# Attention unit loop: rebalanced ScalarE stream work and earlier VectorE score and coefficient steps

A Trainium2 kernel in raw Bass, reviewed for correctness before it was run.

## The reference

~~~python
import jax, jax.numpy as jnp
from jax import lax
import numpy as np
D_MODEL = 1024
BATCH = 1
SEQ = 256
DEPTH = 2
N_MEM = 256
EPS = 1e-6
NEG = -1e30
NSA_HEAD_DIM = 64
NSA_HEADS = (D_MODEL // 2) // NSA_HEAD_DIM
NSA_KV_GROUPS = 2
NSA_Q_WIDTH = NSA_HEADS * NSA_HEAD_DIM
NSA_KV_WIDTH = NSA_KV_GROUPS * NSA_HEAD_DIM
L_CMP = 32
D_CMP = 16
CMP_HIDDEN = 2 * NSA_HEAD_DIM
L_SLC = 64
N_SLC_SEL = 16
WINDOW = 512
Q_BLOCK = 128
FORCE_BONUS = 1.0e3
SGU_WIDTH = D_MODEL // 4
SGU_GROUPS = 4
SGU_CHUNK = 128
POOL_WIDTH = D_MODEL // 4
POOL_WINDOWS = (2, 4, 8, 16)
N_BRANCH = 3
IN_SPLITS = (NSA_Q_WIDTH, 6 * NSA_KV_WIDTH, 3 * NSA_HEADS, 2 * SGU_WIDTH, POOL_WIDTH, N_BRANCH * D_MODEL)
IN_WIDTH = NSA_Q_WIDTH + 6 * NSA_KV_WIDTH + 3 * NSA_HEADS + 2 * SGU_WIDTH + POOL_WIDTH + N_BRANCH * D_MODEL
XA_HEADS = 4
XA_HEAD_DIM = 128
XA_WIDTH = XA_HEADS * XA_HEAD_DIM
PEER_HEADS = 8
PEER_KEYS = 128
PEER_EXPERTS = PEER_KEYS * PEER_KEYS
PEER_QDIM = 128
PEER_TOPK = 16
PEER_BLOCK = 128
kernel_name = "hybrid_nsa_sgu_pool_peer_block"
def rms_norm(x, g):
    xf = x.astype(jnp.float32)
    y = xf * lax.rsqrt(jnp.mean(xf * xf, axis=-1, keepdims=True) + EPS)
    return (y * g).astype(x.dtype)
def layer_norm(x, g, b):
    xf = x.astype(jnp.float32)
    mu = jnp.mean(xf, axis=-1, keepdims=True)
    var = jnp.mean(jnp.square(xf - mu), axis=-1, keepdims=True)
    return ((xf - mu) * lax.rsqrt(var + EPS) * g + b).astype(x.dtype)
def masked_softmax(s, mask):
    s = jnp.where(mask, s.astype(jnp.float32), NEG)
    e = jnp.exp(s - jnp.max(s, axis=-1, keepdims=True)) * mask
    return e / jnp.maximum(jnp.sum(e, axis=-1, keepdims=True), 1e-30)
def nsa_attention(q, kv, gate_logits, q_norm, k_norm, cmp_pe, cmp_w1, cmp_w2):
    B, S, H, dk = q.shape
    G = NSA_KV_GROUPS
    R = H // G
    scale = dk ** -0.5
    q = rms_norm(q, q_norm)
    n_cmp = (S - L_CMP) // D_CMP + 1
    cmp_idx = np.arange(n_cmp)[:, None] * D_CMP + np.arange(L_CMP)[None, :]
    kv_raw = jnp.moveaxis(kv[:, :, 0:2], 2, 0)
    blocks = kv_raw[:, :, cmp_idx] + cmp_pe[:, None, None, :, None, :]
    hid = jax.nn.gelu(jnp.einsum('cbnlgd,clde->cbnge', blocks, cmp_w1))
    comp = jnp.einsum('cbnge,ced->cbngd', hid, cmp_w2)
    k_c = rms_norm(comp[0], k_norm[0])
    v_c = comp[1]
    cmp_end = jnp.asarray(np.arange(n_cmp) * D_CMP + L_CMP - 1)
    n_slc = S // L_SLC
    n_sel = min(N_SLC_SEL, n_slc)
    c0 = np.arange(n_cmp)[:, None] * D_CMP
    s0 = np.arange(n_slc)[None, :] * L_SLC
    overlap = np.minimum(c0 + L_CMP, s0 + L_SLC) - np.maximum(c0, s0)
    cmp_to_slc = jnp.asarray(np.maximum(overlap, 0) / D_CMP, dtype=jnp.float32)
    k_s = rms_norm(kv[:, :, 2], k_norm[1]).reshape(B, n_slc, L_SLC, G, dk).transpose(0, 3, 1, 2, 4)
    v_s = kv[:, :, 3].reshape(B, n_slc, L_SLC, G, dk).transpose(0, 3, 1, 2, 4)
    pad = ((0, 0), (WINDOW, 0), (0, 0), (0, 0))
    k_w = jnp.pad(rms_norm(kv[:, :, 4], k_norm[2]), pad)
    v_w = jnp.pad(kv[:, :, 5], pad)
    n_qb = S // Q_BLOCK
    q_blocks = q.reshape(B, n_qb, Q_BLOCK, G, R, dk).transpose(1, 0, 2, 3, 4, 5)
    g_blocks = jax.nn.sigmoid(gate_logits.astype(jnp.float32)).reshape(B, n_qb, Q_BLOCK, G, R, 3)
    g_blocks = g_blocks.transpose(1, 0, 2, 3, 4, 5)
    gather = jax.vmap(jax.vmap(lambda kb, i: kb[i]))
    def block(args):
        qb, qblk, gblk = args
        t = qb * Q_BLOCK + jnp.arange(Q_BLOCK)
        s = jnp.einsum('bqgrd,bngd->bgrqn', qblk, k_c) * scale
        p_c = masked_softmax(s, cmp_end[None, :] <= t[:, None])
        o_c = jnp.einsum('bgrqn,bngd->bqgrd', p_c.astype(v_c.dtype), v_c)
        imp = jnp.einsum('bgqn,nj->bgqj', jnp.sum(p_c, axis=2), cmp_to_slc)
        cur = t // L_SLC
        j = jnp.arange(n_slc)[None, :]
        forced = (j == 0) | (j == cur[:, None]) | (j == cur[:, None] - 1)
        sel_score = jnp.where(j <= cur[:, None], imp + FORCE_BONUS * forced, NEG)
        top_val, top_idx = lax.top_k(sel_score, n_sel)
        k_sel = gather(k_s, top_idx)
        v_sel = gather(v_s, top_idx)
        pos = top_idx[..., None] * L_SLC + jnp.arange(L_SLC)
        mask_s = (top_val[..., None] > 0.5 * NEG) & (pos <= t[:, None, None])
        s = jnp.einsum('bqgrd,bgqnld->bgrqnl', qblk, k_sel) * scale
        p_s = masked_softmax(s.reshape(B, G, R, Q_BLOCK, n_sel * L_SLC),
                             mask_s.reshape(B, G, 1, Q_BLOCK, n_sel * L_SLC)).reshape(s.shape)
        o_s = jnp.einsum('bgrqnl,bgqnld->bqgrd', p_s.astype(v_sel.dtype), v_sel)
        k_win = lax.dynamic_slice_in_dim(k_w, qb * Q_BLOCK, WINDOW + Q_BLOCK, axis=1)
        v_win = lax.dynamic_slice_in_dim(v_w, qb * Q_BLOCK, WINDOW + Q_BLOCK, axis=1)
        kpos = qb * Q_BLOCK - WINDOW + jnp.arange(WINDOW + Q_BLOCK)
        delta = t[:, None] - kpos[None, :]
        mask_w = (delta >= 0) & (delta < WINDOW) & (kpos[None, :] >= 0)
        s = jnp.einsum('bqgrd,bkgd->bgrqk', qblk, k_win) * scale
        p_w = masked_softmax(s, mask_w)
        o_w = jnp.einsum('bgrqk,bkgd->bqgrd', p_w.astype(v_win.dtype), v_win)
        o = (gblk[..., 0:1] * o_c + gblk[..., 1:2] * o_s + gblk[..., 2:3] * o_w)
        return o.astype(qblk.dtype)
    out = lax.map(block, (jnp.arange(n_qb), q_blocks, g_blocks))
    return out.transpose(1, 0, 2, 3, 4, 5).reshape(B, S, H * dk)
def spatial_gating(zg, ln_g, ln_b, w_s, b_s):
    B, S, _ = zg.shape
    zg = jax.nn.gelu(zg)
    u, v = jnp.split(zg, 2, axis=-1)
    v = layer_norm(v, ln_g, ln_b)
    n_ch = S // SGU_CHUNK
    v = v.reshape(B, n_ch, SGU_CHUNK, SGU_GROUPS, SGU_WIDTH // SGU_GROUPS)
    w = w_s * jnp.tril(jnp.ones((SGU_CHUNK, SGU_CHUNK), w_s.dtype))
    mixed = jnp.einsum('gts,bnsgc->bntgc', w, v) + b_s.T[:, :, None]
    return u * mixed.reshape(B, S, SGU_WIDTH)
def multiscale_pool(p, w_pool, scale):
    B, S, C = p.shape
    cg = C // len(POOL_WINDOWS)
    pf = p.astype(jnp.float32)
    csum = jnp.cumsum(pf, axis=1)
    csum_pad = jnp.pad(csum, ((0, 0), (1, 0), (0, 0)))
    pos = jnp.arange(S)
    outs = []
    for gi, w in enumerate(POOL_WINDOWS):
        sl = slice(gi * cg, (gi + 1) * cg)
        lower = jnp.pad(csum_pad[:, :S - w + 1, sl], ((0, 0), (w - 1, 0), (0, 0)))
        count = jnp.minimum(pos + 1, w).astype(jnp.float32)[None, :, None]
        outs.append((csum[:, :, sl] - lower) / count - pf[:, :, sl])
    d = jnp.stack(outs, axis=2)
    y = jnp.einsum('bsgc,gcd->bsgd', d, w_pool.astype(jnp.float32)).reshape(B, S, C) * scale
    return y.astype(p.dtype)
def memory_xattn(h, mem_h, wq, wk, wv, q_norm, k_norm, wo):
    B, S, _ = h.shape
    M = mem_h.shape[1]
    q = rms_norm((h @ wq).reshape(B, S, XA_HEADS, XA_HEAD_DIM), q_norm)
    k = rms_norm((mem_h @ wk).reshape(B, M, XA_HEADS, XA_HEAD_DIM), k_norm)
    v = (mem_h @ wv).reshape(B, M, XA_HEADS, XA_HEAD_DIM)
    s = jnp.einsum('bshd,bmhd->bhsm', q, k).astype(jnp.float32) * (XA_HEAD_DIM ** -0.5)
    p = jax.nn.softmax(s, axis=-1)
    o = jnp.einsum('bhsm,bmhd->bshd', p.astype(v.dtype), v).reshape(B, S, XA_WIDTH)
    return o @ wo
def peer_ffn(h, wq, keys1, keys2, u_tab, v_tab):
    B, S, D = h.shape
    half = PEER_QDIM // 2
    tokens = h.reshape(-1, PEER_BLOCK, D)
    def step(ht):
        T = ht.shape[0]
        q = (ht @ wq).reshape(T, PEER_HEADS, 2, half)
        s1 = jnp.einsum('thd,kd->thk', q[:, :, 0], keys1).astype(jnp.float32)
        s2 = jnp.einsum('thd,kd->thk', q[:, :, 1], keys2).astype(jnp.float32)
        v1, i1 = lax.top_k(s1, PEER_TOPK)
        v2, i2 = lax.top_k(s2, PEER_TOPK)
        cand = (v1[..., :, None] + v2[..., None, :]).reshape(T, PEER_HEADS, PEER_TOPK * PEER_TOPK)
        cv, ci = lax.top_k(cand, PEER_TOPK)
        a = jnp.take_along_axis(i1, ci // PEER_TOPK, axis=-1)
        b = jnp.take_along_axis(i2, ci % PEER_TOPK, axis=-1)
        e = a * PEER_KEYS + b
        g = jax.nn.softmax(cv, axis=-1)
        act = jax.nn.gelu(jnp.einsum('thkd,td->thk', u_tab[e], ht))
        return jnp.einsum('thk,thkd->td', (g * act).astype(ht.dtype), v_tab[e])
    return lax.map(step, tokens).reshape(B, S, D)
def setup_inputs(seed: int = 0) -> dict:
    key = jax.random.key(seed)
    ks = iter(jax.random.split(key, 40))
    f32 = jnp.float32
    L, D, dk = DEPTH, D_MODEL, NSA_HEAD_DIM
    cg = POOL_WIDTH // len(POOL_WINDOWS)
    def nrm(shape, scale):
        return jax.random.normal(next(ks), shape, f32) * scale
    def gain(shape):
        return 1.0 + 0.02 * jax.random.normal(next(ks), shape, f32)
    return {
        "x": nrm((BATCH, SEQ, D), 1.0),
        "mem": nrm((BATCH, N_MEM, D), 1.0),
        "mix_norm": gain((L, D)),
        "w_in": nrm((L, D, IN_WIDTH), D ** -0.5),
        "nsa_q_norm": gain((L, dk)),
        "nsa_k_norm": gain((L, 3, dk)),
        "cmp_pe": nrm((L, 2, L_CMP, dk), 0.5),
        "cmp_w1": nrm((L, 2, L_CMP, dk, CMP_HIDDEN), (L_CMP * dk) ** -0.5),
        "cmp_w2": nrm((L, 2, CMP_HIDDEN, dk), CMP_HIDDEN ** -0.5),
        "sgu_ln_g": gain((L, SGU_WIDTH)),
        "sgu_ln_b": nrm((L, SGU_WIDTH), 0.02),
        "sgu_w": nrm((L, SGU_GROUPS, SGU_CHUNK, SGU_CHUNK), SGU_CHUNK ** -0.5),
        "sgu_b": gain((L, SGU_GROUPS, SGU_CHUNK)),
        "pool_w": nrm((L, len(POOL_WINDOWS), cg, cg), cg ** -0.5),
        "pool_scale": gain((L, POOL_WIDTH)),
        "lift_a": nrm((L, NSA_Q_WIDTH, D), NSA_Q_WIDTH ** -0.5),
        "lift_b": nrm((L, SGU_WIDTH, D), SGU_WIDTH ** -0.5),
        "lift_c": nrm((L, POOL_WIDTH, D), POOL_WIDTH ** -0.5),
        "w_out": nrm((L, D, D), D ** -0.5),
        "xa_norm": gain((L, D)),
        "mem_norm": gain((L, D)),
        "xa_wq": nrm((L, D, XA_WIDTH), D ** -0.5),
        "xa_wk": nrm((L, D, XA_WIDTH), D ** -0.5),
        "xa_wv": nrm((L, D, XA_WIDTH), D ** -0.5),
        "xa_q_norm": gain((L, XA_HEAD_DIM)),
        "xa_k_norm": gain((L, XA_HEAD_DIM)),
        "xa_wo": nrm((L, XA_WIDTH, D), XA_WIDTH ** -0.5),
        "ffn_norm": gain((L, D)),
        "peer_wq": nrm((L, D, PEER_HEADS * PEER_QDIM), D ** -0.5),
        "peer_keys1": nrm((L, PEER_KEYS, PEER_QDIM // 2), (PEER_QDIM // 2) ** -0.5),
        "peer_keys2": nrm((L, PEER_KEYS, PEER_QDIM // 2), (PEER_QDIM // 2) ** -0.5),
        "peer_u": nrm((L, PEER_EXPERTS, D), D ** -0.5),
        "peer_v": nrm((L, PEER_EXPERTS, D), 0.25),
    }
def reference(x, mem, mix_norm, w_in, nsa_q_norm, nsa_k_norm, cmp_pe, cmp_w1, cmp_w2,
              sgu_ln_g, sgu_ln_b, sgu_w, sgu_b, pool_w, pool_scale, lift_a, lift_b, lift_c,
              w_out, xa_norm, mem_norm, xa_wq, xa_wk, xa_wv, xa_q_norm, xa_k_norm, xa_wo,
              ffn_norm, peer_wq, peer_keys1, peer_keys2, peer_u, peer_v):
    B, S, D = x.shape
    split_points = [int(c) for c in np.cumsum(IN_SPLITS)[:-1]]
    for l in range(DEPTH):
        h = rms_norm(x, mix_norm[l])
        z = h @ w_in[l]
        z_q, z_kv, z_g, z_sgu, z_pool, z_merge = jnp.split(z, split_points, axis=-1)
        o_a = nsa_attention(z_q.reshape(B, S, NSA_HEADS, NSA_HEAD_DIM),
                            z_kv.reshape(B, S, 6, NSA_KV_GROUPS, NSA_HEAD_DIM),
                            z_g.reshape(B, S, NSA_HEADS, 3),
                            nsa_q_norm[l], nsa_k_norm[l], cmp_pe[l], cmp_w1[l], cmp_w2[l])
        o_b = spatial_gating(z_sgu, sgu_ln_g[l], sgu_ln_b[l], sgu_w[l], sgu_b[l])
        o_c = multiscale_pool(z_pool, pool_w[l], pool_scale[l])
        gate = jax.nn.sigmoid(z_merge.astype(jnp.float32)).reshape(B, S, N_BRANCH, D).astype(x.dtype)
        merged = (gate[:, :, 0] * (o_a @ lift_a[l]) + gate[:, :, 1] * (o_b @ lift_b[l])
                  + gate[:, :, 2] * (o_c @ lift_c[l]))
        x = x + merged @ w_out[l]
        x = x + memory_xattn(rms_norm(x, xa_norm[l]), rms_norm(mem, mem_norm[l]),
                             xa_wq[l], xa_wk[l], xa_wv[l], xa_q_norm[l], xa_k_norm[l], xa_wo[l])
        x = x + peer_ffn(rms_norm(x, ffn_norm[l]), peer_wq[l], peer_keys1[l], peer_keys2[l],
                         peer_u[l], peer_v[l])
    return x
_drawn_inputs = setup_inputs
def setup_inputs(seed=0):
    import zlib
    import numpy as np
    out = dict(_drawn_inputs(seed))
    spreads = {}
    factors = {'nsa_q_norm': 7.905,
     'nsa_k_norm': 6.932,
     'sgu_ln_g': 4.647,
     'sgu_ln_b': 4.864,
     'sgu_b': 3.74,
     'pool_scale': 3.207,
     'xa_norm': 6.751,
     'mem_norm': 5.666,
     'xa_q_norm': 6.623,
     'xa_k_norm': 6.771,
     'ffn_norm': 3.818}
    for name, (base, spread) in spreads.items():
        noise = np.random.default_rng([zlib.crc32(name.encode()), seed]).standard_normal(out[name].shape)
        drawn = base * np.exp(spread * noise) if base else spread * noise
        out[name] = __import__('jax').numpy.asarray(drawn.astype(out[name].dtype))
    for name, factor in factors.items():
        out[name] = (out[name] * factor).astype(out[name].dtype)
    return out
~~~

## The kernel before

This version passed the check below.

Parts that the change does not touch are left out, as marked.

~~~python
from contextlib import ExitStack
import numpy as np
import concourse.bass as bass
from concourse import mybir
F32 = mybir.dt.float32
F32R = mybir.dt.float32r
BF16 = mybir.dt.bfloat16
U32 = mybir.dt.uint32
ALU = mybir.AluOpType
ACT = mybir.ActivationFunctionType
AX = mybir.AxisListType
P = 128
DEPTH, D, S, MEM = 2, 1024, 256, 256
EPS, NEG = 1e-6, -1e30
HEADS, DK, KVG = 8, 64, 2
PAIRS = HEADS // 2
L_CMP, D_CMP, CMP_HID = 32, 16, 128
N_CMP = (S - L_CMP) // D_CMP + 1
NP_ = 16
SGU_W, SGU_G, POOL_W = 256, 4, 256
WINDOWS = (2, 4, 8, 16)
XH, XD = 4, 128
PH, KEYS, TOPK = 8, 128, 16
T = S // P
KD = D // P
COL = 512
LOWEST = -3.0e38
PER_CHUNK = 2
SLOTS = 4
RAW = 4
HELD = RAW * PER_CHUNK
BLOCKS = (["mem_k", "mem_v", "z_q", "z_kv0", "z_kv1", "z_sgu"] + [f"z_m{i}" for i in range(6)]
          + ["lift_b0", "lift_c0", "lift_a0", "lift_b1", "lift_c1", "lift_a1"]
          + ["out0", "out1", "xq", "xo0", "xo1", "pq0", "pq1"])
DEPTH_OF = {"lift_a": 4, "lift_b": 2, "lift_c": 2, "xo": 4}
ROWS = dict(mem_k=("mem", 0), mem_v=("mem", 0), lift_a=("br", 0), lift_b=("br", 4), lift_c=("br", 6), out=("mg", 0),
            xq=("xa", 0), xo=("xo", 0), pq=("fu", 0))
SECOND = ("mi", "mix", "mg", "fu")
def pieces_of(block):
    return DEPTH_OF.get(block.rstrip("01"), KD)
ORDER = [(b, k) for b in BLOCKS for k in range(pieces_of(b))]
_at = ORDER.index(("out0", 0))
ORDER[_at:_at + 2 * KD] = [(b, 4 * half + k) for half in range(2) for b in ("out0", "out1") for k in range(4)]
PROJ = len(ORDER)
U_PIECES = V_PIECES = KEYS * 2
PIECES = PROJ + U_PIECES + V_PIECES
CHUNKS = PIECES // PER_CHUNK
LAST = {b: ORDER.index((b, pieces_of(b) - 1)) + 1 for b in BLOCKS}
SHARED = PROJ + U_PIECES + V_PIECES // 2
PARITY = {b: i % 2 for i, b in enumerate(BLOCKS)}
assert PROJ % HELD == 0
USES = [(f"mem_T{i}", i) for i in range(4)] + [(f"mix_T{i}", i) for i in range(4)]
# ... lines 53 to 55 left out
UNITS = [(t, br, j) for t in range(T) for br in range(2) for j in range(PAIRS)]
USES += [("s0", 0), ("s1", 1)]
for _u in range(len(UNITS)):
    USES += [(f"p_T{_u}", 2)]
    if _u + 2 < len(UNITS):
        USES += [(f"s{_u + 2}", _u % 2)]
    if _u % (2 * PAIRS) == 0:
        USES += [(f"o{_u // (2 * PAIRS)}", 3)]
    USES += {1: [("pc_T", 2)]}.get(_u, [])
USES += [("br_T2", 0)]
USES += [(f"mg_T{i}", (i + 3) % 4) for i in range(4)] + [(f"xa_T{i}", (i + 3) % 4) for i in range(4)]
USES += [("xq_T0", 0), ("xq_T1", 1)]
XUNITS = [(t, j) for t in range(T) for j in range(XH // 2)]
USES += [(f"xs{u}", u) for u in range(len(XUNITS))] + [(f"xp_T{u}", u) for u in range(len(XUNITS))]
USES += [("xo_0", 0), ("xo_1", 2), ("xo_T0", 1), ("xo_T1", 3)]
USES += [(f"{r}_T{i}", (i + 2) % 4) for r in ("fu", "ff") for i in range(4)]
# ... lines 72 to 74 left out
G_TOK = 8
G_STEPS = S // G_TOK
HALF = KEYS // 2
LOAD_AT, MEM_AT = HALF + 4, (HALF + 20, HALF + 28, HALF + 36, HALF + 44)
PARTS = 3
EXP_AT, SLOTS_AT = 56, 60
assert 2 * G_STEPS == HALF
C_MIX, C_XA, C_FFN, C_MEM = 0, 8, 16, 24
C_QN, C_KN, C_XQN, C_XKN, C_PSC, C_SB, C_END = 32, 33, 36, 37, 38, 40, 44
K_ID, K_IO, K_CM, K_CN, K_C1, K_BM, K_I16 = 0, 128, 256, 512, 544, 576, 584
K_END = K_I16 + 16 + 1
OWN = [("memx", T * D), ("xn", T * D), ("mk", T * 512), ("mv", T * 512), ("mkT", XH * MEM), ("zkv", T * 768),
       ("zp", T * POOL_W), ("gates", T * 3072), ("ng", T * 24), ("knd", T * 512), ("KV2", 4 * S), ("blk", 2 * 16 * 32),
       ("w1", 4096), ("w2", 128), ("pe", 32), ("kTm", 2 * 4 * S), ("qT", PAIRS * S), ("ob", T * SGU_W),
       ("vn", T * SGU_W), ("sgw", 512), ("pw", 512), ("keys", 256), ("lnrow", 512), ("zgw", 192), ("tril", 128),
       ("pm", 1536), ("tmp", T * 512), ("cmp", 1024)]
REUSE = {"zq": ("memx", 0), "sg": ("memx", 1024), "rawd": ("mk", 0), "dT": ("mk", 0),
# ... lines 92 to 94 left out
OFF = {}
# ... lines 96 to 102 left out
BIG = KEYS * S
# ... lines 104 to 109 left out
def trunk(nc, x, mem, stream, cols, parb, parr, lnrow, zgw, consts, pm, tril, out):
    ctx = ExitStack()
    with ctx:
        def sb(name, shape, dt=F32):
            return ctx.enter_context(nc.sbuf_tensor(name, shape, dt))
        def sem(name):
            return ctx.enter_context(nc.semaphore(name))
# ... lines 117 to 119 left out
        X = sb("X", [P, T, D])
# ... lines 121 to 138 left out
        def region(name, size, *dims):
            v = big[:, OFF[name]:OFF[name] + size]
            if not dims:
                return v
            names = "abcde"[:len(dims)]
            return v.rearrange(f"p ({' '.join(names)}) -> p {' '.join(names)}", **dict(zip(names[1:], dims[1:])))
        memx, xn, junk = (region(n, T * D, T, D) for n in ("memx", "xn", "junk"))
# ... lines 146 to 158 left out
        kTm = region("kTm", 2 * 4 * S, 2, KVG, 2, S)
        qT = region("qT", PAIRS * S, PAIRS, S)
        sring = region("sring", 1024, 2, 2, 256)
        pT = region("pT", 1024, 2, 4, 128)
# ... lines 163 to 233 left out
        acc = ctx.enter_context(nc.psum_tensor("acc", [P, 4, COL], F32))
        aux = ctx.enter_context(nc.psum_tensor("aux", [P, 4, COL], F32))
# ... lines 236 to 248 left out
        PER = dict(
# ... lines 250 to 258 left out
            cs_ready=1, cs_exp=1, pc_ready=1,
            s_ready=len(UNITS), p_exp=len(UNITS), p_coef=len(UNITS), p_scaled=len(UNITS), o_hi=T, merged_ready=2,
            xq_rows=1, xq_square=T,
            xq_mean=1, xq_sqrt=1, xs_ready=len(XUNITS), xo_ready=T,
            cv_ready=1, w_exp=1, w_ready=1,
            u_sum=KEYS - HALF, u_out=KEYS, hot_a_made=2 * G_STEPS, hot_b_made=2 * G_STEPS, hot_w_made=2 * G_STEPS, g_full=2 * G_STEPS, g_out=2 * G_STEPS,
            eg_hi=KEYS, eg_ready=KEYS,
            acc_free0=sum(v == 0 for v in PARITY.values()), acc_free1=sum(v == 1 for v in PARITY.values()))
        PRIMED = dict(layer_free=2, u_out=4, g_out=2, acc_free0=1, acc_free1=1)
# ... lines 268 to 365 left out
        def _(act):
# ... lines 367 to 391 left out
            with act.Fori(0, DEPTH) as layer:
# ... lines 393 to 395 left out
                PER_TURN = RAW * PER_CHUNK
                TURNS = CHUNKS // RAW * 16
# ... lines 398 to 409 left out
                    a.wait_pieces(LAST[b])
                    for t in range(T):
                        a.step(nc.scalar.activation(gates[:, t, m * COL:(m + 1) * COL], acc[:, PARITY[b] * 2 + t, :],
                                                    ACT.Tanh, scale=0.5), block=b if t == T - 1 else None)
                def hi_T(name, k0, nk, gain=1.0):
                    a.wait_filled(name)
                    src = bank(name).rearrange("p (k t) -> p k t", t=S)
                    for k in range(nk):
                        scale = gain if isinstance(gain, float) else col[:, gain + k:gain + k + 1]
                        a.step(nc.scalar.activation(rows_of(name[:2], k0)[0][:, k0 + k, :], src[:, k, :], ACT.Copy,
                                                    scale=scale), "hi_T" if k == nk - 1 else None)
                def half_squares(n):
                    for t in range(T):
                        a.step(nc.scalar.activation(junk[:, t, 0:COL], X[:, t, n * COL:(n + 1) * COL], ACT.Square,
                                                    accum_out=xsq[:, 2 * n + t:2 * n + t + 1]),
                               "x_sq" if n and t else None)
                def root(v, mean, done_name, k=1):
                    a.wait(mean, k)
                    a.step(nc.scalar.activation(v, v, ACT.Sqrt), done_name)
                for t in range(T):
                    hi(1)
                    a.wait("layer_free", t - 1)
                    if t == 0:
                        act.wait_ge(x_in, 16)
                    a.step(nc.scalar.activation(junk[:, t, :], X[:, t, :], ACT.Square, accum_out=ssx[:, t:t + 1]),
                           "x_sq" if t else None)
                hi(2)
                root(factors, "x_mean", "x_sqrt", 1)
                params = sig["params"].sem
                for name, size, src in (("zgw", 192, zgw), ("w1", 4256, parb), ("sgw", 1280, parr)):
                    act.dma_start(big[:, OFF[name]:OFF[name] + size],
                                  src[bass.ds(layer, 1)].rearrange("o p c -> p (o c)")).then_inc(params, 16)
                    hi(1)
                act.dma_start(lnr, lnrow[bass.ds(layer, 1)].broadcast_to((P, 512))).then_inc(params, 16)
                hi(1)
                act.dma_start(trl, tril).then_inc(params, 16)
                hi(1)
                act.dma_start(big[:, OFF["pm"]:OFF["pm"] + 1536], pm).then_inc(params, 16)
                hi(1)
                for i in range(2):
                    hi_T(f"mix_T{i}", 2 * i, 2, C_MIX + 2 * i)
                hi(3)
                a.wait_pieces(14)
                hi_T("mix_T2", 4, 2, C_MIX + 4)
                hi(2)
                a.wait_pieces(16)
                hi_T("mix_T3", 6, 2, C_MIX + 6)
                hi(4)
                root(ssh[:, 0:8], "mk_mean", "mk_sqrt")
                hi(29)
                root(ssh, "qk_mean", "qk_sqrt")
                a.wait_pieces(LAST["z_sgu"])
                for t in range(T):
                    a.step(nc.scalar.activation(sg[:, t, :], acc[:, PARITY["z_sgu"] * 2 + t, :], ACT.Gelu_apprx_tanh),
                           block="z_sgu" if t == T - 1 else None)
                a.wait_filled("zg")
                a.step(nc.scalar.activation(ng, bank("zg")[:, 0:48].rearrange("p (t c) -> p t c", t=T), ACT.Tanh,
                                            scale=0.5),
                       drains="zg")
                hi(2)
                root(mvr[:, :, 1], "ln_mean", "ln_sqrt")
                hi(4)
                a.wait_filled("hid_p")
                a.step(nc.scalar.activation(hid_parts, bank("hid_p")[:, 0:CMP_HID], ACT.Copy), drains="hid_p")
                a.wait_filled("hid")
                a.step(nc.scalar.activation(hidT[:, :, :, 0:N_CMP], bank("hid")[:, 0:64].rearrange(
                    "p (c g n) -> p c g n", c=2, g=2)[:, :, :, 0:N_CMP], ACT.Gelu_apprx_tanh), drains="hid")
                hi(3)
                a.wait("kc_mean")
                a.step(nc.scalar.activation(ssk[0:32], ssk[0:32], ACT.Sqrt), "kc_sqrt")
                hi(7, True)
                def values_hi(t):
                    a.wait_filled(f"o{t}")
                    a.step(nc.scalar.activation(h_hi[:, 0:PAIRS, t * P:(t + 1) * P],
                                                bank(f"o{t}").rearrange("p (j s) -> p j s", j=PAIRS), ACT.Copy, scale=0.5), "o_hi")
                for u, (t, br, j) in enumerate(UNITS):
                    w = P * (t + 1)
                    a.wait("s_ready", u + 1)
                    for h in range(2):
                        a.step(nc.scalar.activation(sring[:, u % 2, h, 0:w], sring[:, u % 2, h, 0:w], ACT.Exp,
                                                    bias=nmx[:, u % 2, h:h + 1],
                                                    accum_out=sums[:, (t * 2 + br) % 2, 2 * j + h:2 * j + h + 1]),
                               "p_exp" if h == 1 else None)
                    if due:
                        read_gates(due.pop())
                    if u == 0:
                        a.wait("cs_ready")
                        a.step(nc.scalar.activation(sc, sc, ACT.Exp), "cs_exp")
                    if u == PAIRS * 2 + 1:
                        values_hi(0)
                    hi(1, u < len(UNITS) - 1)
                    a.wait("p_coef", u + 1)
                    for h in range(2):
                        a.step(nc.scalar.activation(sring[:, u % 2, h, 0:w], sring[:, u % 2, h, 0:w], ACT.Copy,
                                                    scale=coef[:, 2 * (u % 2) + h:2 * (u % 2) + h + 1]),
                               "p_scaled" if h == 1 else None)
                    if u == len(UNITS) - 1:
                        a.wait_pieces(LAST["z_m5"] - 2)
                        hi_T("br_T2", 4, 2)
                    hi(1, u < len(UNITS) - 1)
                for k in range(2):
                    a.step(nc.scalar.activation(h_hi[:, 6 + k, :], yT[:, k, :], ACT.Copy), "hi_T" if k else None)
                read_gates(5)
                values_hi(1)
                hi(12)
                for n in range(2):
                    for i in (2 * n, 2 * n + 1):
                        hi_T(f"mg_T{i}", 2 * i, 2, 0.5)
                    hi((8, 10)[n])
                for n in range(2):
                    for i in (2 * n, 2 * n + 1):
                        hi_T(f"xa_T{i}", 2 * i, 2, C_XA + 2 * i)
                    if n == 1:
                        hi(2)
                    a.wait_block(f"out{n}")
                    half_squares(n)
                    hi((3, 2)[n])
                root(ssx, "x_mean", "x_sqrt", 2)
                hi(3)
                for t in range(T):
                    if t == 0:
                        a.wait("xq_rows")
                    else:
                        a.wait_block("xq")
                    a.step(nc.scalar.activation(xsquare[:, t, :], xqt[:, t, :], ACT.Square), "xq_square")
                for t in range(T):
                    a.wait_filled(f"xq_T{t}")
                    a.step(nc.scalar.activation(xqT[:, :, t * P:(t + 1) * P], bank(f"xq_T{t}").rearrange("p (h s) -> p h s", h=XH),
                                                ACT.Copy, scale=col[:, C_XQN:C_XQN + 1]), drains=f"xq_T{t}")
                root(ssh[:, 0:8], "xq_mean", "xq_sqrt")
                a.step(nc.scalar.activation(st[:, 96:97], ident[:, 0:1], ACT.Exp))
                for u, (t, j) in enumerate(XUNITS):
                    a.wait("xs_ready", u + 1)
                    for h in range(2):
                        a.step(nc.scalar.activation(xring[:, u, h, :], bank(f"xs{u}")[:, h * MEM:(h + 1) * MEM],
                                                    ACT.Exp, scale=ssh[:, 4 * t + 2 * j + h:4 * t + 2 * j + h + 1], bias=xmx[:, u, h:h + 1],
                                                    accum_out=sums[:, t, 2 * j + h:2 * j + h + 1]),
                               **(dict(drains=f"xs{u}") if h else {}))
                for i in range(2):
                    hi_T(f"xo_T{i}", 2 * i, 2)
                hi(6)
                for n in range(2):
                    for i in (2 * n, 2 * n + 1):
                        hi_T(f"fu_T{i}", 2 * i, 2, C_FFN + 2 * i)
                    if n == 1:
                        hi(2)
                    a.wait_block(f"xo{n}")
                    half_squares(n)
                    hi((3, 2)[n])
                root(ssx, "x_mean", "x_sqrt", 3)
                hi(3)
                for i in range(2):
                    hi_T(f"ff_T{i}", 2 * i, 2, C_FFN + 2 * i)
                hi(6)
                a.wait_pieces(LAST["pq1"] - 2)
                hi_T("ff_T2", 4, 2, C_FFN + 4)
                hi(2)
                a.wait_pieces(LAST["pq1"])
                hi_T("ff_T3", 6, 2, C_FFN + 6)
                assert done[0] == PROJ + SLOTS
                def key_rows(i, key):
                    at = slice(key, key + 1) if isinstance(i, int) else bass.ds(i * 4 + key, 1)
                    return experts[:, at, :].rearrange("p o t -> p (o t)")
                def key_out(i, key):
                    if key < HALF:
                        act.wait_ge(used, layer * PIECES + i * 8 + (PROJ + SLOTS + 2 * (key + 1)))
                        rows = acc[:, (key + 2) % 4, 0:S]
                    else:
                        act.wait_ge(sig["u_sum"].sem, layer * (KEYS - HALF) + i * 4 + (key + 1 - HALF))
                        rows = key_rows(i, key)
                    nc.scalar.activation(key_rows(i, key), rows, ACT.Gelu_apprx_tanh).then_inc(sig["u_out"].sem, 1)
                def key_hi(i, key):
                    if key >= 2:
# ... lines 583 to 644 left out
        def _(pe_):
# ... lines 646 to 660 left out
            with pe_.Fori(0, DEPTH) as layer:
# ... lines 662 to 682 left out
                def rows_there(tag, kt):
                    if (tag, kt // 2) not in waited:
                        waited.add((tag, kt // 2))
                        if (tag, kt) == ("br", 6):
                            e.wait("yrows_ready")
                        elif tag == "br" and kt < PAIRS:
                            e.wait_drained("o1")
                        else:
# ... lines 691 to 753 left out
                for t in range(T):
                    use = f"pool_d{t}"
                    e.wait_bank_free(use)
                    for g in range(4):
                        dst = bank(use)[0:DK, g * P:(g + 1) * P]
                        chans = slice(g * DK, (g + 1) * DK)
                        ins = pe_.matmul(dst, zp[:, t, chans], pmx[:, t, g, :], start=True, stop=(t == 0))
                        if t:
                            ins = pe_.matmul(dst, zp[:, 0, chans], pmx[:, 2, g, :], start=False, stop=True)
                    fill(ins, use)
                e.wait_drained("hid_p")
                e.wait_bank_free("hid")
                fill(pe_.matmul(bank("hid")[:, 0:64], hid_parts, fold, start=True, stop=True), "hid")
                take(3)
                e.wait_drained("hid")
                e.wait_bank_free("cmp_k")
                fill(pe_.matmul(bank("cmp_k")[0:32, 0:DK], hidT[:, 0, :, :], w2[:, 0, :],
                                start=True, stop=True), "cmp_k")
                e.wait("hidrep")
                e.wait_bank_free("cmp_v")
                fill(pe_.matmul(bank("cmp_v")[:, 0:DK], hid_rep, w2[:, 1, :], start=True, stop=True), "cmp_v")
                take(3)
                e.wait("sgw_ready")
                e.wait("vn_ready")
                e.wait_bank_free("mixed")
                for t in range(T):
                    for g in range(SGU_G):
                        at = t * SGU_W + g * 64
                        ins = pe_.matmul(bank("mixed")[:, at:at + 64], sgw[:, g, :], vn[:, t, g * 64:(g + 1) * 64],
                                         start=True, stop=True)
                fill(ins, "mixed")
                e.wait_drained("pool_d1")
# ... lines 786 to 796 left out
                e.settle()
                transposes("kc_T", [kcd[0:32]], waited=True)
                take(2)
                def scores(u):
                    t, br, j = UNITS[u]
                    w = P * (t + 1)
                    e.wait_bank_free(f"s{u}")
                    fill(pe_.matmul(bank(f"s{u}")[:, 0:2 * w], qT[:, j, t * P:(t + 1) * P], kTm[:, br, j // 2, :, 0:w],
                                    start=True, stop=True), f"s{u}")
                e.wait_drained("q_T1")
                e.wait_drained("kn_T1")
# ... lines 808 to 811 left out
                for t in range(T):
                    for j in range(PAIRS):
                        at = t * P + j * 32
                        ins = pe_.matmul(bank("cmp_s")[:, at:at + 32], qT[:, j, t * P:(t + 1) * P], KcB[:, j // 2, :, :],
                                         start=True, stop=True)
                fill(ins, "cmp_s")
                for u, (t, br, j) in enumerate(UNITS):
                    if u == len(UNITS) - 1:
                        rows_T(["br_T2"], ob)
                    take(1)
                    e.wait("p_scaled", u + 1)
                    transposes(f"p_T{u}", [sring[:, u % 2, h, c * P:(c + 1) * P] for h in range(2) for c in range(t + 1)])
                    if u + 2 < len(UNITS):
                        scores(u + 2)
                    take(1)
                    e.wait_drained(f"p_T{u}")
                    use = f"o{t}"
                    first, last = (br, j) == (0, 0), (br, j) == (1, PAIRS - 1)
                    g = j // 2
                    if first:
                        e.wait_bank_free(use)
                    for c in range(t + 1):
                        for h in range(2):
                            ins = pe_.matmul(bank(use)[h * DK:(h + 1) * DK, j * P:(j + 1) * P],
                                             zkv[:, c, 3 + 2 * br, g * DK:(g + 1) * DK], pT[:, u % 2, h * (t + 1) + c, :],
                                             start=first and c == 0, stop=(br == 1 and c == t), skip_group_check=True)
                    if last:
                        fill(ins, use)
# ... lines 840 to 842 left out
                    if (br, j) == (0, 2):
                        e.wait_drained("pc_T")
                        e.wait_drained("cmp_v")
                        for pair in range(PAIRS):
                            pe_.matmul(bank(use)[:, pair * P:(pair + 1) * P], vblk[:, pair * P:(pair + 1) * P], pcT[:, t, :],
                                       start=False, stop=False, skip_group_check=True)
                take(12)
                for n in range(2):
# ... lines 851 to 863 left out
                def xscores(u):
                    t, j = XUNITS[u]
                    e.wait_bank_free(f"xs{u}")
                    for h in range(2):
                        ins = pe_.matmul(bank(f"xs{u}")[:, h * MEM:(h + 1) * MEM], xqT[:, 2 * j + h, t * P:(t + 1) * P],
                                         mkT[:, 2 * j + h, :], start=True, stop=True)
                    fill(ins, f"xs{u}")
                def xprobs(u):
# ... lines 872 to 886 left out
                e.wait_block("mem_v")
                for u in range(len(XUNITS)):
                    e.wait_drained(f"xq_T{XUNITS[u][0]}")
                    xscores(u)
                xprobs(0)
                for u in range(len(XUNITS)):
                    if u + 1 < len(XUNITS):
                        xprobs(u + 1)
                    xvalues(u)
# ... lines 896 to 948 left out
                for t in range(T):
                    for i in range(4):
                        use = f"ps{t}_{i}"
                        e.wait_bank_free(use)
                        for h in range(2):
                            ins = pe_.matmul(bank(use)[:, h * 256:(h + 1) * 256], pqT[:, 2 * i + h, t * P:(t + 1) * P],
                                             keys, start=True, stop=True)
                        fill(ins, use)
                def weights_step(i, s, half, done=0):
# ... lines 958 to 961 left out
                    for r in range(G_TOK):
                        for c in range(PARTS):
                            ins = pe_.matmul(into[:, r, :], hot_b[:, r, :], hot_w[s][:, r, c, :],
                                             start=(r == 0 and c == 0), stop=(c == PARTS - 1), skip_group_check=True)
                    ins.then_inc(sig["g_full"].sem, 1)
                e.settle()
# ... lines 968 to 1020 left out
        def _(dve):
            V = nc.vector
# ... lines 1023 to 1050 left out
            with dve.Fori(0, DEPTH) as layer:
# ... lines 1052 to 1077 left out
                def read_block(b, dsts, scale=None):
                    d.wait_pieces(LAST[b])
                    n = len(dsts)
                    for i, (t, c0, c1, dst) in enumerate(dsts):
                        src = acc[:, PARITY[b] * 2 + t, c0:c1]
# ... lines 1083 to 1205 left out
                d.step(V.tensor_tensor(vblk.rearrange("p (h c) -> p h c", h=8),
                                       bank("cmp_v")[:, 0:DK].unsqueeze(1).broadcast_to((P, 8, DK)),
                                       bmask.unsqueeze(2).broadcast_to((P, 8, DK)), ALU.mult), drains="cmp_v")
                d.wait("kc_sqrt")
                d.step(V.reciprocal(ssk[0:32], ssk[0:32]))
                d.step(V.tensor_scalar(kcd[0:32], kcs[0:32].unsqueeze(1).broadcast_to((32, 2, DK)), ssk[0:32], None, ALU.mult),
                       "kcd_ready")
                d.wait_filled("mixed")
                for t in range(T):
                    for g in range(SGU_G):
                        cs = slice(g * 64, (g + 1) * 64)
                        at = t * SGU_W + g * 64
                        ins = stt(ob[:, t, cs], bank("mixed")[:, at:at + 64], col[:, C_SB + g:C_SB + g + 1], sg[:, t, cs],
                                  ALU.add, ALU.mult)
                        if t == T - 1 and g == SGU_G - 1:
                            d.step(ins, drains="mixed")
                        else:
                            d.step(ins)
                sig["ob_ready"].sent += 1
                dve.sem_inc(sig["ob_ready"].sem, 1)
                d.wait_filled("pool_y")
                for m in range(2):
                    ins = V.tensor_scalar(yT[:, m, :], bank("pool_y")[:, m * S:(m + 1) * S],
                                          col[:, C_PSC + m:C_PSC + m + 1], None, ALU.mult)
                    if m:
                        d.step(ins, drains="pool_y")
                    else:
                        d.step(ins)
                d.wait_filled("kc_T")
                kct = bank("kc_T")[:, 0:32].rearrange("p (g n) -> p g n", g=2)
                for h in range(2):
                    ps = slice(h * DK, (h + 1) * DK)
                    ins = V.tensor_scalar(KcB[ps, :, h, 0:N_CMP], kct[ps, :, 0:N_CMP], col[ps, C_KN:C_KN + 1], None, ALU.mult)
                    if h:
                        d.step(ins, drains="kc_T")
                    else:
                        d.step(ins)
                def unit_scores(u):
                    t, br, j = UNITS[u]
                    w = P * (t + 1)
                    use = f"s{u}"
                    mask = (cmask[:, P:2 * P] if t == 0 else cmask).unsqueeze(1).broadcast_to((P, 2, w))
                    d.wait_filled(use)
                    d.step(stt(sring[:, u % 2, :, 0:w], bank(use)[:, 0:2 * w].rearrange("p (h s) -> p h s", h=2), DK ** -0.5,
                               mask, ALU.mult, ALU.add), drains=use)
                    d.step(V.tensor_reduce(nmx[:, u % 2, :], sring[:, u % 2, :, 0:w], AX.X, ALU.max, negate=True), "s_ready")
                unit_scores(0)
                d.wait_filled("cmp_s")
                for t in range(T):
                    ins = stt(sc[:, t], bank("cmp_s")[:, t * P:(t + 1) * P].rearrange("p (h n) -> p h n", h=8), DK ** -0.5,
                              cneg[:, t, :].unsqueeze(1).broadcast_to((P, 8, 16)), ALU.mult, ALU.add)
                    if t:
                        d.step(ins, drains="cmp_s")
                    else:
                        d.step(ins)
                scf = sc.rearrange("p t h n -> p (t h) n")
                cmb = cmx.unsqueeze(2).broadcast_to((P, 16, 16))
                d.step(V.tensor_reduce(cmx, scf, AX.X, ALU.max))
                d.step(V.tensor_tensor(scf, scf, cmb, ALU.subtract), "cs_ready")
                def unit_coef(u):
                    t, br, j = UNITS[u]
                    v = coef[:, 2 * (u % 2):2 * (u % 2) + 2]
                    d.wait("p_exp", u + 1)
                    d.step(V.reciprocal(v, sums[:, (t * 2 + br) % 2, 2 * j:2 * j + 2]))
                    d.step(stt(v, ng[:, t, 6 * j + 1 + br:6 * j + 6:3], 1.0, v, ALU.add, ALU.mult), "p_coef")
                def values_lo(t):
                    d.wait("o_hi", t + 1)
                    ts = slice(t * P, (t + 1) * P)
                    d.step(stt(h_lo[:, 0:PAIRS, ts], bank(f"o{t}").rearrange("p (j s) -> p j s", j=PAIRS), 0.5,
                               h_hi[:, 0:PAIRS, ts].bitcast(F32), ALU.mult, ALU.subtract), drains=f"o{t}")
                d.wait_drained("zg")
                unit_coef(0)
                unit_scores(1)
                for u, (t, br, j) in enumerate(UNITS):
                    use = f"p_T{u}"
                    if u == 2 * PAIRS:
                        values_lo(0)
                    d.wait_filled(use)
                    n = 2 * (t + 1)
                    d.step(V.tensor_copy(pT[:, u % 2, 0:n, :], bank(use)[:, 0:n * P].rearrange("p (n s) -> p n s", n=n)), drains=use)
                    if u + 1 < len(UNITS):
                        unit_coef(u + 1)
                    if u + 2 < len(UNITS):
                        unit_scores(u + 2)
                    if u == 0:
                        d.wait("cs_exp")
                        d.step(V.tensor_tensor(sc, sc, cone.unsqueeze(2).broadcast_to((P, 2, 8, 16)), ALU.mult))
                        d.step(V.tensor_reduce(cmx, scf, AX.X, ALU.add))
                        d.step(V.tensor_scalar(cmx, cmx, 1e-30, None, ALU.max))
                        d.step(V.reciprocal(cmx, cmx))
                        for c in range(T):
                            d.step(stt(cmx[:, 8 * c:8 * c + 8], ng[:, c, 0:24:3], 1.0, cmx[:, 8 * c:8 * c + 8], ALU.add, ALU.mult))
                        d.step(V.tensor_tensor(scf, scf, cmb, ALU.mult), "pc_ready")
                    if u == 1:
                        d.wait_filled("pc_T")
                        d.step(V.tensor_copy(pcT, bank("pc_T")[:, 0:256].rearrange("p (t s) -> p t s", t=2)), drains="pc_T")
                    if u == len(UNITS) - 1:
                        lo_T("br_T2", 4, 2)
                        lo_T("yrows_ready", 6, 2, src=yT)
                values_lo(1)
                d.wait_block("z_m4")
                d.wait_block("z_m5")
                def gate(branch, n, first):
                    b = f"lift_{'abc'[branch]}{n}"
                    d.wait_pieces(LAST[b])
                    gs = slice(branch * D + n * COL, branch * D + (n + 1) * COL)
                    cs = slice(n * COL, (n + 1) * COL)
                    for t in range(T):
                        dst = merged[:, t, cs] if first else tmp[:, t, :]
                        d.step(stt(dst, gates[:, t, gs], 1.0, acc[:, PARITY[b] * 2 + t, :], ALU.add, ALU.mult),
                               block=b if t else None)
                    if not first:
                        d.step(V.tensor_tensor(merged[:, :, cs], merged[:, :, cs], tmp, ALU.add),
                               "merged_ready" if branch == 0 else None)
                gate(1, 0, True)
                gate(2, 0, False)
                gate(0, 0, False)
                gate(1, 1, True)
                for i in range(2):
                    lo_T(f"mg_T{i}", 2 * i, 2, 0.5)
                gate(2, 1, False)
                gate(0, 1, False)
                for i in range(2, 4):
                    lo_T(f"mg_T{i}", 2 * i, 2, 0.5)
                def add_block(b, n):
                    d.wait_pieces(LAST[b])
                    for t in range(T):
                        v = X[:, t, n * COL:(n + 1) * COL]
                        d.step(V.tensor_tensor(v, v, acc[:, PARITY[b] * 2 + t, :], ALU.add), block=b if t else None)
                def add_rows(block, tag, gain, k):
                    for n in range(2):
                        add_block(f"{block}{n}", n)
                        for i in (2 * n, 2 * n + 1):
                            lo_T(f"{tag}_T{i}", 2 * i, 2, gain + 2 * i)
                    d.wait("x_sq", k)
                    d.step(V.tensor_tensor(ssx, xsq[:, 0:2], xsq[:, 2:4], ALU.add))
                    mean(ssx, D, "x_mean")
                    d.wait("x_sqrt", k)
                    d.step(V.reciprocal(ssx, ssx))
                add_rows("out", "xa", C_XA, 2)
                d.wait_pieces(LAST["xq"])
                for t in range(T):
                    d.step(V.tensor_scalar(xqt[:, t, :], acc[:, PARITY["xq"] * 2 + t, :], ssx[:, t:t + 1], None, ALU.mult),
                           **(dict(block="xq") if t else dict(name="xq_rows")))
                for t in range(T):
                    d.wait("xq_square", t + 1)
                    d.step(V.tensor_reduce(ssh[:, 4 * t:4 * t + 4], xsquare[:, t, :].rearrange("p (h c) -> p h c", c=XD), AX.X, ALU.add))
                    if t:
                        mean(ssh[:, 0:8], XD, "xq_mean")
                d.wait("xq_sqrt")
                d.step(V.reciprocal(ssh[:, 0:8], ssh[:, 0:8]))
                d.step(V.tensor_scalar(ssh[:, 0:8], ssh[:, 0:8], XD ** -0.5, None, ALU.mult))
                def x_scores(u):
                    t, j = XUNITS[u]
                    d.wait_filled(f"xs{u}")
                    m = xmx[:, u, :]
                    d.step(V.tensor_reduce(m, bank(f"xs{u}").rearrange("p (h m) -> p h m", h=2), AX.X, ALU.max, negate=True))
                    d.step(V.tensor_tensor(m, m, ssh[:, 4 * t + 2 * j:4 * t + 2 * j + 2], ALU.mult), "xs_ready")
                def x_probs(u):
# ... lines 1365 to 1579 left out
def constants():
# ... lines 1581 to 1592 left out
    tril = (r[:, None] <= r[None, :]).astype(np.float32)
    pm = np.zeros((3, len(WINDOWS), S // T, P), np.float32)
    for g, w in enumerate(WINDOWS):
        m = np.zeros((S, S), np.float32)
# ... lines 1597 to 1601 left out
def layouts(inp):
# ... lines 1603 to 1627 left out
    cols[:DEPTH, :, C_QN] = np.tile(inp["nsa_q_norm"], (1, 2))
    cols[:DEPTH, :, C_KN:C_KN + 3] = np.tile(inp["nsa_k_norm"], (1, 1, 2)).transpose(0, 2, 1)
# ... lines 1630 to 1649 left out
_INS = ["x", "mem", "stream", "cols", "parb", "parr", "lnrow", "zgw", "consts", "pm", "tril"]
def kernel(**inputs):
# ... lines 1652 to 1655 left out
    aps = {k: nc.dram_tensor(k + "_dram", arrays[k].shape, mybir.dt.float32, kind="ExternalInput").ap() for k in _INS}
    out = nc.dram_tensor("out_dram", (S, D), mybir.dt.float32, kind="ExternalOutput").ap()
# ... lines 1658 to 1661 left out
~~~

## The change

The change shortens the softmax chain between ScalarE and VectorE in the attention unit loop. ScalarE enters the loop after four weight-stream pieces instead of seven and does the other three after the loop. The copy of the first token block's output moves behind the probability scaling that TensorE waits for. VectorE computes the second unit's scores before the first unit's coefficients, and each next unit's coefficients before it copies the current transposed probabilities out of PSUM.

~~~diff
--- before.py
+++ after.py
@@ -476,9 +476,9 @@
                     "p (c g n) -> p c g n", c=2, g=2)[:, :, :, 0:N_CMP], ACT.Gelu_apprx_tanh), drains="hid")
                 hi(3)
                 a.wait("kc_mean")
                 a.step(nc.scalar.activation(ssk[0:32], ssk[0:32], ACT.Sqrt), "kc_sqrt")
-                hi(7, True)
+                hi(4, True)
                 def values_hi(t):
                     a.wait_filled(f"o{t}")
                     a.step(nc.scalar.activation(h_hi[:, 0:PAIRS, t * P:(t + 1) * P],
                                                 bank(f"o{t}").rearrange("p (j s) -> p j s", j=PAIRS), ACT.Copy, scale=0.5), "o_hi")
@@ -494,22 +494,23 @@
                         read_gates(due.pop())
                     if u == 0:
                         a.wait("cs_ready")
                         a.step(nc.scalar.activation(sc, sc, ACT.Exp), "cs_exp")
-                    if u == PAIRS * 2 + 1:
-                        values_hi(0)
                     hi(1, u < len(UNITS) - 1)
                     a.wait("p_coef", u + 1)
                     for h in range(2):
                         a.step(nc.scalar.activation(sring[:, u % 2, h, 0:w], sring[:, u % 2, h, 0:w], ACT.Copy,
                                                     scale=coef[:, 2 * (u % 2) + h:2 * (u % 2) + h + 1]),
                                "p_scaled" if h == 1 else None)
+                    if u == PAIRS * 2 + 1:
+                        values_hi(0)
                     if u == len(UNITS) - 1:
                         a.wait_pieces(LAST["z_m5"] - 2)
                         hi_T("br_T2", 4, 2)
                     hi(1, u < len(UNITS) - 1)
                 for k in range(2):
                     a.step(nc.scalar.activation(h_hi[:, 6 + k, :], yT[:, k, :], ACT.Copy), "hi_T" if k else None)
+                hi(3, True)
                 read_gates(5)
                 values_hi(1)
                 hi(12)
                 for n in range(2):
@@ -1272,20 +1273,20 @@
                     d.wait("o_hi", t + 1)
                     ts = slice(t * P, (t + 1) * P)
                     d.step(stt(h_lo[:, 0:PAIRS, ts], bank(f"o{t}").rearrange("p (j s) -> p j s", j=PAIRS), 0.5,
                                h_hi[:, 0:PAIRS, ts].bitcast(F32), ALU.mult, ALU.subtract), drains=f"o{t}")
+                unit_scores(1)
                 d.wait_drained("zg")
                 unit_coef(0)
-                unit_scores(1)
                 for u, (t, br, j) in enumerate(UNITS):
                     use = f"p_T{u}"
+                    if u + 1 < len(UNITS):
+                        unit_coef(u + 1)
                     if u == 2 * PAIRS:
                         values_lo(0)
                     d.wait_filled(use)
                     n = 2 * (t + 1)
                     d.step(V.tensor_copy(pT[:, u % 2, 0:n, :], bank(use)[:, 0:n * P].rearrange("p (n s) -> p n s", n=n)), drains=use)
-                    if u + 1 < len(UNITS):
-                        unit_coef(u + 1)
                     if u + 2 < len(UNITS):
                         unit_scores(u + 2)
                     if u == 0:
                         d.wait("cs_exp")
~~~

## The check

The check is the build for the chip, then a run in the instruction-level simulator with its race detector on. The run must end, and the outputs must be finite and agree with the reference within bounds. The ways it can end:

A. it passes
B. a data race: two accesses to the same memory (SBUF, PSUM or DRAM) that nothing orders, a PSUM bank conflict among them
C. a semaphore race: a wait that different increments can meet, or an increment or clear that is not ordered with a wait and can change what the wait sees
D. deadlock or hang: instructions wait on each other for ever, whether the build finds the cycle, the simulator stops, or the run times out
E. NaN or inf turns up in an output or on the way
F. wrong values: finite, but they differ from the reference by more than the check allows
G. a read of memory that was never written or still holds another tile's data, or an access out of bounds
H. the build refuses the kernel: no space, an operand or instruction that the hardware rules do not allow, or a check of the builder such as low-precision accumulation
I. the chip stops the program with an error

## The review, before the run

**VectorE reordering.** `unit_coef(u + 1)` now runs before `d.wait_filled(use)`.
- Its wait is `p_exp` = u+2. ScalarE reaches that after scaling unit u, with `s_ready` = u+2 already sent in the previous trip. It does not need the copy of `p_T{u}`, so there is no cycle.
- `coef` has two slots. Writing slot (u+1)%2 overwrites the coefficients of unit u-1. VectorE has already passed `wait_filled(p_T{u-1})`, which TensorE fills only after `e.wait("p_scaled", u)`. Safe.
- `unit_scores(u + 2)` stays behind the `p_T{u}` fill, so `sring[u % 2]` has been read by then. `nmx` is covered by `p_exp`.
- The early `unit_scores(1)` writes slot 1 only and waits for its own bank. `kc_sqrt`, which VectorE waited for earlier, already follows the `zg` drain on ScalarE.

**`values_hi(0)`.** At u=8 VectorE issues `unit_coef(9)`, then `values_lo(0)`, which waits for `o_hi`. ScalarE at unit 9 gets `p_coef` = 10, scales, then sends `o_hi`. `o0` was filled in unit 7. No deadlock.

**Stream counts.** The ScalarE `hi` calls up to the assertion add up to 160 per layer. `assert done[0] == PROJ + SLOTS` therefore means `done` starts at 4. With four slots, preparing piece p must wait until TensorE has used piece p-4.
- Before: `done` is 68 at loop entry and 100 at loop exit.
- After: 65 at entry, 97 at exit, and 100 after `hi(3, True)`.
- TensorE must have taken at least 64 pieces at loop entry, or the old version would have stopped. With 64 it needs piece 65+2u before `p_scaled`, and ScalarE has prepared 66+2u by then. It runs with one piece to spare. The total is unchanged, so the assertion holds.
- Gate reads move about two units later. They still come well before the accumulator of the same parity is needed: `z_m1` must be read before piece 73, which is unit 4. The helper itself is not shown.

**Activation rows 4 to 7.** `rows_of` takes the row index. The waits around it show that tags in `SECOND` have their own storage for rows 0–3 and share rows 4–7 of `h_hi`:
- `wait_pieces(14)` and `wait_pieces(16)` precede `mix_T2` and `mix_T3`. Those are exactly the last `mem_v` uses of rows 4–5 and 6–7.
- `LAST["pq1"] - 2` and `LAST["pq1"]` guard `ff_T2` and `ff_T3` in the same way.
- `LAST["z_m5"] - 2` = 94 guards `br_T2`, rows 4–5.

`z_m5` is pieces 89–96. Piece 95 reads row 6 and piece 96 reads row 7 of the mix activations.

After the loop ScalarE overwrites these rows: `nc.scalar.activation(h_hi[:, 6 + k, :], yT[:, k, :], ACT.Copy)`. That line has no wait of its own.
- Before, the last `hi(1, ...)` of the loop prepared piece 100, so it had waited for piece 96 to be used. That slot wait was the only order for the overwrite.
- Now the last `hi` before the copy prepares piece 97 and waits only for 93. The explicit wait reaches 94. The three calls that would reach 96 stand after the copy, in `hi(3, True)`.

No other edge repairs this. At 64 pieces on entry, TensorE has used 94 when it transposes `br_T2`. It takes 95 before waiting for `p_scaled` 16 and takes 96 after the `p_T15` transposes. ScalarE sends `p_scaled` 16, drains `br_T2`, does one `hi` and writes rows 6 and 7. Nothing tells it that 95 or 96 finished. The engines are independent processors ordered only by semaphores (Trainium skill, "Trainium Architecture — The Big Picture").

The same gap reaches VectorE: `lo_T("yrows_ready", 6, 2, src=yT)` appears to follow the ScalarE `hi_T` signal, and would overwrite `h_lo` row 7, which piece 96 should also read.

**Numerics and shapes.** No operand, dtype or formula changes. If the overlap really occurred, `z_m5` would be computed from `yT` rows, but the detector should report the unordered pair first.

**Least trusted place:** the `yT` copy into `h_hi[:, 6 + k, :]`, now ahead of `hi(3, True)`. The remaining doubt is that `rows_of` and `hi` are not shown.

A 8%, B 80%, C 1%, D 6%, E 0.5%, F 3%, G 0.5%, H 0.5%, I 0.5%.

Forecast: B

## The result

The version failed with a data race.

~~~text
RaceCondition: Single-core race (core 0)
WRITE(h_rows) without proper synchronization with prior op READ(h_rows) which is PE instruction #868, but this WRITE is only synchronized with PE instructions through #866.
Prior Instruction I-4569 :  PE Matmult out=[dt.float32@acc_set+1024:[[2048, 128], [1, 512]]] in=[dt.float32r@w_lo_set+1024:[[2048, 128], [1, 512]], dt.float32r@h_rows_set+3072:[[4096, 128], [1, 128]]] start_tensor_calc=False stop_tensor_calc=False tile_size=(128, 128) tile_position=(0, 0) 
Current Instruction I-1158 : ACT Activation out=[dt.float32r@h_rows_set+3072:[[4096, 128], [1, 256]]] in=[dt.float32@big_set+26320:[[32768, 128], [1, 256]], 0, 1, 0] func=ActivationFunctionType.Copy  update:S[act_step]++1
~~~

## The repair

A later version passed the same check. Against the failing version:

~~~diff
--- before.py
+++ after.py
@@ -501,21 +501,22 @@
                         a.step(nc.scalar.activation(sring[:, u % 2, h, 0:w], sring[:, u % 2, h, 0:w], ACT.Copy,
                                                     scale=coef[:, 2 * (u % 2) + h:2 * (u % 2) + h + 1]),
                                "p_scaled" if h == 1 else None)
                     if u == PAIRS * 2 + 1:
                         values_hi(0)
                     if u == len(UNITS) - 1:
                         a.wait_pieces(LAST["z_m5"] - 2)
                         hi_T("br_T2", 4, 2)
                     hi(1, u < len(UNITS) - 1)
+                hi(3, True)
+                a.wait_pieces(LAST["z_m5"])
                 for k in range(2):
                     a.step(nc.scalar.activation(h_hi[:, 6 + k, :], yT[:, k, :], ACT.Copy), "hi_T" if k else None)
-                hi(3, True)
                 read_gates(5)
                 values_hi(1)
                 hi(12)
                 for n in range(2):
                     for i in (2 * n, 2 * n + 1):
                         hi_T(f"mg_T{i}", 2 * i, 2, 0.5)
                     hi((8, 10)[n])
                 for n in range(2):
                     for i in (2 * n, 2 * n + 1):
~~~

## Why

**The fault.** After the unit loop, ScalarE writes rows 6 and 7 of the high activations:

`nc.scalar.activation(h_hi[:, 6 + k, :], yT[:, k, :], ACT.Copy)`

This line has no wait of its own. TensorE reads the same rows in the last two pieces of `z_m5`, which are pieces 95 and 96 (twelve blocks of eight, so `z_m5` is 89 to 96). The change took the order between the two away.

**The slot arithmetic.** `done` starts at 4, and with `SLOTS = 4`, preparing piece p implies that piece p-4 has been used. The `hi` body is left out, so this is inferred from `assert done[0] == PROJ + SLOTS` and from both versions' behaviour.
- Before: 68 prepared at loop entry, two per unit, 100 after sixteen units. The last `hi` waited for piece 96. That accidental wait covered both rows.
- After `hi(4, True)`: 65 at entry, 97 at exit, so the last slot wait reaches only 93. The explicit `a.wait_pieces(LAST["z_m5"] - 2)` reaches 94. The three slot waits that reach 94, 95 and 96 stand in `hi(3, True)`, below the copy.

In the last unit TensorE issues `rows_T(["br_T2"], ob)`, then `take(1)` for piece 95. ScalarE waits for the `br_T2` fill, which precedes piece 95, then drains it, does one `hi` and writes.

**The message fits piece 95, row 6.**
- The write is a ScalarE `Copy` from `big_set` into `h_rows`. Of the ScalarE copies shown into these rows, only the `yT` copy reads `big`.
- The matmul writes `acc_set+1024`, which is `acc[:, 2, :]`. `z_m5` is block 11, parity 1, so its t = 0 output is index 2.
- It reads `w_lo_set+1024`. With 512 columns per slot that is slot 2, and piece 95, counted from zero as 94, is 2 modulo 4.
- Both flags `start_tensor_calc` and `stop_tensor_calc` are False, as for a middle piece.
- Both accesses start at `h_rows_set+3072`. That is row 6 if high and low rows alternate (6 × 512). The layout lines are left out.

"Only synchronized with PE instructions through #866" fits ScalarE's knowledge ending at the `br_T2` transposes. The exact identity of #866 is not counted out.

**The repair.** It moves `hi(3, True)` above the copy and adds `a.wait_pieces(LAST["z_m5"])`, a wait for piece 96.
- The added wait states the real condition: every reader of rows 6 and 7 has finished. It is a true order edge, so it cures the fault.
- By the slot arithmetic, the moved `hi(3, True)` alone would also reach piece 96, but only as a by-product of the schedule.
- The added wait alone should also be enough. ScalarE has already prepared 97, so TensorE can still take 95 and 96 and no cycle arises. Neither half was run alone.

VectorE's `lo_T("yrows_ready", 6, 2, src=yT)` is untouched. By `p_T15` it knows that piece 95 is finished, since TensorE takes 95 before those transposes, but not 96. If it follows the `hi_T` signal, as seems likely, the repaired wait covers its write of row 7 too. `lo_T` is not shown, and no message names that write.

**Not involved.** The repaired version keeps the VectorE reordering, the later `values_hi(0)` and the lower count `hi(4, True)`, and it passes. The lower count, with the three displaced steps put after the copy, is what exposed the copy; the lower count is legal once the copy has its own wait.

## On a chip

It could do harm on a chip: the architecture page of the Trainium skill says that engines run independently and that unsynchronised access to the same memory is a real hazard. If ScalarE gets ahead, pieces 95 and 96 multiply the `z_m5` weights by `yT` rows, and part of the third branch's gate comes out wrong with no error. Whether the timing would ever let this happen is not shown by any run.

## The review in hindsight

The review named the line, the missing edge and the right letter. The deciding step was to count the slot waits at one point of the program in both versions: "the last `hi` before the copy prepares piece 97 and waits only for 93", against 100 and 96 before. It then asked what else could order the overwrite, and closed that by TensorE's code order: the `br_T2` transposes come before piece 95 is taken.

It rightly checked that the total of `hi` calls was unchanged without taking that for safety: the assertion holds while the order at the copy is lost. Its doubt about `rows_of` was fair, since that helper is left out, and the message agrees with its reading that `z_m5` pieces read the rows being overwritten.

Its VectorE remark also named only row 7, which agrees with TensorE taking piece 95 before the `p_T15` transposes. The run reports only the ScalarE write, so that part remains untested.

## What to carry to other kernels

When a change moves ring or stream steps across other code, recount at every buffer overwrite in between which consumer step those waits had covered. An unchanged total and a passing end-of-trip assertion say nothing about the order at a point inside the trip. Give each overwrite of a shared buffer its own wait for the last read on each engine that reads it, as the repair does for TensorE with `a.wait_pieces(LAST["z_m5"])`, so that it does not depend on a slot wait placed for another purpose.
